# A change to a kernel

A Trainium2 kernel in raw Bass. Each change is traced through the code before it is run; then its result is given, and at the end why.

## The inputs

From the reference program:

~~~python
D_MODEL = 1024
BATCH = 1
SEQ = 256
DEPTH = 2
HEAD_DIM = 64
NSA_HEADS = 8
NSA_KV_HEADS = 2
NSA_GROUP = NSA_HEADS // NSA_KV_HEADS
MOBA_HEADS = 8
MIX_WIDTH = (NSA_HEADS + MOBA_HEADS) * HEAD_DIM
ROT_DIM = HEAD_DIM // 4
ROPE_THETA = 500000.0
CMP_LEN = 32
CMP_STRIDE = 16
CMP_HIDDEN = 256
SLC_BLOCK = 64
SLC_TOPN = 16
WINDOW = 512
MOBA_BLOCK = 256
MOBA_TOPK = 3
Q_BLOCK = 128
SLC_CHUNK = 128
MOBA_CHUNK = 32
D_FF = 2816
EPS = 1e-6
NEG = -1e30
FORCE_BONUS = 1e4
NSA_Q_COLS = NSA_HEADS * HEAD_DIM
NSA_KV_COLS = 3 * 2 * NSA_KV_HEADS * HEAD_DIM
NSA_GATE_COLS = NSA_HEADS * 3
MOBA_COLS = 3 * MOBA_HEADS * HEAD_DIM
IN_COLS = NSA_Q_COLS + NSA_KV_COLS + NSA_GATE_COLS + MOBA_COLS
A_HEADS = 8
IDX_HEADS = 4
IDX_DIM = 64
TOPK_MAX = 256
B_HEADS = 4
B_VDIM = 2 * HEAD_DIM
D_A = A_HEADS * HEAD_DIM
D_B = B_HEADS * B_VDIM
FFN_HIDDEN = -(-8 * D_MODEL // (3 * 256)) * 256
ROPE_THETA_2 = 10000.0
DENSE_Q_BLOCK = 128
SPARSE_Q_BLOCK = 32
POS_OFFSET_MAX = 4096
def setup_inputs(seed=0):
    out = dict(first_inputs(seed))
    for name, value in second_inputs(seed + 1).items():
        if name != "x":
            out[name + "_2"] = value
    return out
def setup_inputs(seed=0):
    import zlib
    import numpy as np
    out = dict(_drawn_inputs(seed))
    spreads = {}
    factors = {'pos_ck': 4.485,
     'norm_ffn2': 2.704,
     'a_q_norm_2': 8.0,
     'a_k_norm_2': 8.0,
     'idx_k_norm_2': 3.909,
     'b_q_norm_2': 6.398,
     'b_k_norm_2': 6.788,
     'b_subln_2': 3.718,
     'ffn_norm_2': 2.725}
    for name, (base, spread) in spreads.items():
        noise = np.random.default_rng([zlib.crc32(name.encode()), seed]).standard_normal(out[name].shape)
        drawn = base * np.exp(spread * noise) if base else spread * noise
        out[name] = __import__('jax').numpy.asarray(drawn.astype(out[name].dtype))
    for name, factor in factors.items():
        out[name] = (out[name] * factor).astype(out[name].dtype)
    return out
~~~

## The kernel

This version passes the check below. Parts that the changes do not touch are left out, as marked.

~~~python
import math
from contextlib import ExitStack
import concourse.bass as bass
from concourse import mybir
import numpy as np
ALU = mybir.AluOpType
ACT = mybir.ActivationFunctionType
AX = mybir.AxisListType
F32 = mybir.dt.float32
F32R = mybir.dt.float32r
I32 = mybir.dt.int32
P = 128
# ... lines 13 to 15 left out
KC = DM // P
# ... lines 17 to 24 left out
SLOTS = 4
UNIT = 2048
# ... lines 27 to 40 left out
P2_UP = P2_WIN + 2 * len(WIN2)
# ... lines 42 to 44 left out
GAIN_FFN1, GAIN_MIX, GAIN_FFN2, GAIN_ATTN, GAIN_FFN, GAIN_FINAL = (2 * KC * k for k in range(6))
# ... lines 46 to 68 left out
def build(nc, I, out):
    L = DEPTH
    with ExitStack() as ctx:
        def sb(name, shape, dt=F32):
            return ctx.enter_context(nc.sbuf_tensor(name, shape, dt))
        def sem(name):
            return ctx.enter_context(nc.semaphore(name))
        raw = sb("raw", [P, SLOTS, UNIT])
        w_hi = sb("w_hi", [P, SLOTS, UNIT], F32R)
        w_lo = sb("w_lo", [P, SLOTS, UNIT], F32R)
# ... lines 79 to 81 left out
        aT_hi, aT_lo = aT[:, 0], aT[:, 1]
# ... lines 83 to 110 left out
        ident = sb("ident", [P, P])
# ... lines 112 to 117 left out
        gain_cols = sb("gain_cols", [P, 88])
# ... lines 119 to 169 left out
        ps = ctx.enter_context(nc.psum_tensor("ps", [P, 8, 512], F32))
        loaded = [sem(f"loaded{s}") for s in range(SLOTS)]
        units_hi = sem("units_hi")
        units_split = sem("units_split")
        units_used = sem("units_used")
        rope_loaded = sem("rope_loaded")
        x_loaded = [sem(f"x_loaded{k}") for k in range(4)]
# ... lines 177 to 180 left out
        setup_loaded = sem("setup_loaded")
        final_gain_loaded = sem("final_gain_loaded")
        params1_loaded = sem("params1_loaded")
        params2_loaded = sem("params2_loaded")
        bias_loaded = sem("bias_loaded")
# ... lines 186 to 193 stand in the diff
        squares = sem("squares")
        mean_sq = sem("mean_sq")
        roots = sem("roots")
        rstd_ready = sem("rstd_ready")
        xn_ready = sem("xn_ready")
        stage_T = sem("stage_T")
        stage_hi = sem("stage_hi")
        stage_ready = sem("stage_ready")
# ... lines 202 to 307 left out
        ITEM2 = [8, 10, 0, 2, 4, 6, 11, 13, 15, 17]
        TBANK2 = [4, 5, 6, 7, 6, 7, 7, 7, 7, 7]
        NEGATED1, NEGATED2 = (6, 9, 10), (4, 5, 8, 9)
        PARTS = ((0, 0), (0, 1), (1, 0), (1, 1))
        FIRST_PARTS = ((0, 0), (1, 0), (0, 1), (1, 1))
        BANK1 = ((0, 1), (2, 3), (0, 1), (2, 3), (0, 1), (0, 1))
        STAGE_BANKS = (4, 5, 6, 7)
        STAGE_BANKS_FFN2 = (5, 6, 7, 2)
        TILE_BANKS = ((0, 4), (2, 6))
        OUT_BANKS1 = ((0, 3), (1, 4))
        BANK2 = ((0, 1), (2, 3), (0, 1), (2, 3), (0, 1), (3, 0), (1, 3), (0, 1), (3, 0), (1, 3), (0, 1))
        UP_BANKS = ((4, 5), (0, 1), (6, 7), (2, 3))
        STAGE_BANKS_YB = (None, 6, None, 7)
        STAGE_BANKS_UP = (4, 6, 5, 7)
        HEAD_NORMS = ((0, 1792, 64, 2), (1, 1860, 32, 3), (2, 2372, 48, 4), (3, 0, 0, 0), (5, 512, 16, 1))
        relu = xn[:, :, 0:384]
# ... lines 324 to 332 left out
        def _(sp):
            def load(st, p, pieces, it=0):
                sp.wait_ge(units_split, st.freed(p, it))
                assert len(pieces) == 2
                for dst, src in pieces:
                    sp.dma_start(dst, src).then_inc(loaded[st.slot(p)], 16)
            def rows_of(w, l, r0, n, c0, m):
                return w[bass.ds(l, 1), r0:r0 + n * P, c0:c0 + m].rearrange("a (c p) m -> p (a c) m", p=P)
            def slot4(st, p):
                return raw[:, st.slot(p), :].rearrange("p (c n) -> p c n", c=4)
            def slot2(st, p):
                return raw[:, st.slot(p), :].rearrange("p (c n) -> p c n", c=2)
            def ffn_loads(st, l, p0, wg, up_off, wu, wd, first=False):
# ... lines 346 to 353 left out
                for t in range(1 if first else 0, 3):
                    tile(t, p0 + 2 * t)
                    if first and t == 1:
# ... lines 357 to 370 left out
            def ffn1_half(j, h, signal):
                for k, w in enumerate((I["w_ffn1_gate"], I["w_ffn1_up"])):
                    r0 = 512 * j + 256 * h
                    sp.dma_start(raw[:, j, :].rearrange("p (c n) -> p c n", c=4)[:, 2 * h:2 * h + 2, 256 * k:256 * k + 256],
                                 w[0:1, r0:r0 + 256, 0:256].rearrange("a (c p) m -> p (a c) m", p=P))\
                        .then_inc(signal, 16)
            def first_x(n):
                i, g = FIRST_PARTS[n]
                sp.dma_start(x[:, i, 512 * g:512 * g + 512], I["x"][0, P * i:P * i + P, 512 * g:512 * g + 512])\
                    .then_inc(x_loaded[n], 16)
            first_x(0)
            ffn1_half(0, 0, half_loaded[0])
            ffn1_half(0, 1, loaded[0])
# ... lines 384 to 387 left out
            ffn1_half(1, 1, loaded[1])
# ... lines 389 to 461 left out
        def _(pool):
# ... lines 463 to 525 left out
            for l in range(L):
                def rotate2(c0, n, tabs, scale=None):
# ... lines 528 to 533 left out
                    if scale is not None:
                        pool.wait_ge(head_sq, scale[1])
# ... lines 536 to 541 left out
                    if scale is not None:
                        pool.wait_ge(head_scale, scale[1])
# ... lines 544 to 582 left out
        def _(act):
            def split(st, p, it=0, m=None, c=4):
                s = st.slot(p)
                act.wait_ge(loaded[s], st.loads(p, it))
                act.wait_ge(units_used, st.freed(p, it))
                src, dst = raw[:, s, :], w_hi[:, s, :]
                if m is not None:
                    src, dst = (a.rearrange("p (c n) -> p c n", c=c)[:, :, 0:m] for a in (src, dst))
                nc.scalar.activation(dst, src, ACT.Copy).then_inc(units_hi, 1)
# ... lines 592 to 601 left out
            def turned_in(st, S, gain, X, p, banks=STAGE_BANKS):
                stage(S, gain, PARTS[:2], banks=banks)
                square(X, 0)
                split(st, p + 2)
                stage(S, gain, PARTS[2:], first=2, banks=banks)
# ... lines 607 to 609 left out
            def stage(S, gain=None, parts=PARTS, first=0, banks=STAGE_BANKS):
                for n, (i, g) in enumerate(parts, first):
                    act.wait_ge(stage_T, S + (n + 1))
                    bank = ps[:, banks[2 * i + g], :].rearrange("p (c t) -> p c t", c=4)
                    tok = slice(P * i, P * i + P)
                    if gain is None:
                        o = nc.scalar.activation(aT_hi[:, 4 * g:4 * g + 4, tok], bank, ACT.Copy)
                    else:
                        for c in range(4):
                            o = nc.scalar.activation(aT_hi[:, 4 * g + c, tok], bank[:, c], ACT.Copy,
                                                     scale=gain_cols[:, gain + 4 * g + c:gain + 4 * g + c + 1])
                    o.then_inc(stage_hi, 1)
            def ffn(st, F, N, p0, nxt, aside=None):
                def tile(t, pt, it=0):
# ... lines 624 to 629 left out
                    nc.scalar.activation(sil[:, b % 2], ps[:, bg:bg + 2, SEQ:2 * SEQ], ACT.Copy).then_inc(gate_lo, 1)
# ... lines 631 to 634 left out
                    nc.scalar.activation(gg[:, b % 2], ps[:, bu:bu + 2, SEQ:2 * SEQ], ACT.Copy).then_inc(up_lo, 1)
                def first_tile():
                    root(N)
                    act.wait_ge(units_used, st.used(p0 + 1))
                    for i in range(2):
                        o = nc.scalar.activation(sil[:, 0, i], ps[:, i, 0:256], ACT.Silu, scale=rstd[:, i:i + 1])
                    o.then_inc(silu_done, 1)
                def first_keep():
                    act.wait_ge(g_T, F + 1)
                    nc.scalar.activation(gT_hi[:, 0:2, :], ps[:, 5, :].rearrange("p (c n) -> p c n", c=2), ACT.Copy)\
                        .then_inc(gT_hi_done, 1)
                def keep(t, b):
# ... lines 647 to 650 left out
                    nc.scalar.activation(gT_hi[:, bass.ds(t * 2, 2), :], gg[:, b % 2], ACT.Copy).then_inc(gT_hi_done, 1)
# ... lines 652 to 660 left out
                nc.scalar.activation(ms[:, 0:1], ident[:, 0:1], ACT.Sqrt)
# ... lines 662 to 667 left out
            def tj(T, k, dst, bank, sign=1.0):
                act.wait_ge(tj_done, T + k + 1)
                nc.scalar.activation(dst, ps[:, bank, 0:dst.shape[1] * SEQ]
                                     .rearrange("p (c n) -> p c n", n=SEQ), ACT.Copy, scale=sign).then_inc(tj_act, 1)
            def rope():
                for n in range(2):
# ... lines 674 to 683 stand in the diff
            nc.scalar.activation(ms[:, 0:1], ident[:, 0:1], ACT.Copy)
            for l in range(L):
                st = stream1(l)
# ... lines 687 to 701 stand in the diff
                    split(st, 3)
                else:
                    turned_in(st, l * STAGES1, GAIN_FFN1 + l * KC, l * 3, P1_FFN1)
                ffn(st, l * 2, l * 3, P1_FFN1, [(st, P1_WIN), (st, P1_WIN + 1)], rope if l == 0 else None)
                act.wait_ge(gains_ready, 2)
                turned_in(st, l * STAGES1 + 4, GAIN_MIX + l * KC, l * 3 + 1, P1_WIN)
                T, J, O = l * TJ1, l * PAIRS1, l * 4
                def evac(n):
# ... lines 710 to 714 left out
                    nc.scalar.activation(dst, src, ACT.Copy, scale=rstd[:, 0:1]).then_inc(proj_act, 1)
                def item(k):
                    tj(T, k, tt1[:, ITEM1[k]:ITEM1[k] + 2, :], TBANK1[k], -1.0 if k in NEGATED1 else 1.0)
                def exps(k):
                    for e in range(2):
                        act.wait_ge(pair_masked, (J + k) * 4 + (2 * e + 2))
                        for i, (c, n) in enumerate(((0, P), (P, 2 * P))):
                            nc.scalar.activation(pair_p[:, k % 2, e, c:c + n], pair_p[:, k % 2, e, c:c + n], ACT.Exp,
                                                 bias=pair_max[:, k % 2, e, i:i + 1], scale=-1.0,
# ... lines 724 to 726 left out
                def probs_turned(k):
# ... lines 728 to 730 left out
                    nc.scalar.activation(pair_pT[k % 2][:, 0, :], ps[:, 6, 0:384], ACT.Copy).then_inc(pair_T_act, 1)
                def out_hi(n, bank, c0, m):
                    nc.scalar.activation(aT_hi[:, n:n + m // SEQ, :], ps[:, bank, c0:c0 + m]
                                         .rearrange("p (c t) -> p c t", t=SEQ), ACT.Copy).then_inc(outT_hi, 1)
# ... lines 735 to 743 left out
                for k, dst in enumerate((kflat, vflat)):
                    o = nc.scalar.activation(dst[:, 0:960].rearrange("p (c n) -> p c n", n=60)[:, :, 0:30],
                                             att[:, 992 + 480 * k:992 + 480 * k + 480]
                                             .rearrange("p (c n) -> p c n", n=30), ACT.Copy)
# ... lines 748 to 776 left out
                nc.scalar.activation(h1, ps[0:60, 1, :].rearrange("p (k n) -> p k n", k=2), ACT.Copy)\
# ... lines 778 to 790 left out
                nc.scalar.activation(flat_cex, flat_csc, ACT.Exp, scale=DH ** -0.5).then_inc(c_exp, 1)
# ... lines 792 to 797 left out
                nc.scalar.activation(pcT[:, 0:P], ps[:, 6, 384:512], ACT.Copy).then_inc(cT_ready_act, 1)
# ... lines 799 to 821 left out
            for l in range(L):
                st = stream2(l)
                B = l * STAGES2 + STAGES1 * L
# ... lines 825 to 851 left out
                def evac_half(n, i):
# ... lines 853 to 857 left out
                    nc.scalar.activation(proj2[:, i, c0:c0 + m], ps[:, BANK2[n][i], 0:m], ACT.Copy,
                                         scale=rstd[:, i:i + 1]).then_inc(tile_done if i else proj_act, 1)
# ... lines 860 to 896 left out
                def probs_turned(k):
# ... lines 898 to 900 left out
                    nc.scalar.activation(pair_pT[k % 2][:, 0, :], ps[:, 6, 0:384], ACT.Copy).then_inc(pair_T_act, 1)
# ... lines 902 to 906 left out
                def sparse_hi(h):
                    act.wait_ge(pair_out, J + (2 * h + 6))
                    nc.scalar.activation(ya_hi[:, 2 * h:2 * h + 2, :],
                                         ps[:, 2 + h, :].rearrange("p (c t) -> p c t", t=SEQ), ACT.Copy)\
                        .then_inc(outT_hi, 1)
                def diff_hi():
                    for i in range(2):
                        act.wait_ge(stage_T, B + (5 + i))
                        nc.scalar.activation(yb_hi[:, :, P * i:P * i + P],
                                             ps[:, 6 + i, :].rearrange("p (c t) -> p c t", c=4), ACT.Copy)\
                            .then_inc(stage_hi, 1)
# ... lines 918 to 926 left out
                if l == 0:
                    for i in range(2):
                        nc.scalar.activation(x[:, i, :], xn[:, i, :], ACT.Copy, scale=rstd[:, 2 + i:3 + i])\
# ... lines 930 to 988 left out
                probs_turned(5)
                act.wait_ge(yb_ms, l + 1)
                nc.scalar.activation(ms[:, 0:8], ms[:, 0:8], ACT.Sqrt).then_inc(yb_root, 1)
                exps(6)
                sparse_hi(0)
# ... lines 994 to 1001 stand in the diff
                gate(GATES2 + DM)
                split(st, P2_UP + 3)
                sparse_hi(1)
                act.wait_ge(tile_done, W + 11)
                gate(GATES2)
                split(st, P2_OUT)
                stage(B + 6, parts=((0, 0), (1, 0)), banks=STAGE_BANKS_UP)
                split(st, P2_OUT + 1)
                split(st, P2_OUT + 2)
                stage(B + 6, parts=((0, 1), (1, 1)), first=2, banks=STAGE_BANKS_UP)
# ... lines 1012 to 1018 left out
        def _(dve):
            V = nc.vector
            def split(st, p, it=0, m=None, c=4):
                s = st.slot(p)
                dve.wait_ge(units_hi, st.index(p, it) + 1)
                a, h, o = raw[:, s, :], w_hi[:, s, :].bitcast(F32), w_lo[:, s, :]
                if m is not None:
                    a, h, o = (v.rearrange("p (c n) -> p c n", c=c)[:, :, 0:m] for v in (a, h, o))
                V.tensor_tensor(o, a, h, ALU.subtract).then_inc(units_split, 1)
# ... lines 1028 to 1042 left out
            def stage(S, gain=None, parts=PARTS, first=0, banks=STAGE_BANKS):
                for n, (i, g) in enumerate(parts, first):
                    dve.wait_ge(stage_hi, S + (n + 1))
                    bank = ps[:, banks[2 * i + g], :].rearrange("p (c t) -> p c t", c=4)
                    tok = slice(P * i, P * i + P)
                    hi = aT_hi[:, 4 * g:4 * g + 4, tok].bitcast(F32)
                    if gain is None:
                        o = V.tensor_tensor(aT_lo[:, 4 * g:4 * g + 4, tok], bank, hi, ALU.subtract)
                    else:
                        for c in range(4):
                            o = V.scalar_tensor_tensor(aT_lo[:, 4 * g + c, tok], bank[:, c],
                                                       gain_cols[:, gain + 4 * g + c:gain + 4 * g + c + 1], hi[:, c],
                                                       ALU.mult, ALU.subtract)
                    o.then_inc(stage_ready, 1)
            def residual(st, R, p_last, scale, S=None, gain=None, src=((0, 1), (2, 3)), banks=STAGE_BANKS,
                         final=False, last=False):
                for i in range(2):
# ... lines 1060 to 1063 left out
                    for n in range(2):
# ... lines 1065 to 1071 left out
                        o = V.scalar_tensor_tensor(xs, ps[:, src[i][n], :],
                                                   sum_scale[:, i:i + 1] if scale is None else scale,
# ... lines 1074 to 1079 left out
                    if i == 0 and S is not None:
                        stage(S, gain, PARTS[:2], banks=banks)
            def turned_in(st, S, gain, p, banks=STAGE_BANKS):
                split(st, p + 2)
                stage(S, gain, PARTS[2:], first=2, banks=banks)
                split(st, p + 3)
            def ffn(st, F, R, N, p0, nxt, scale=0.5, S=None, gain=None, final=False, aside=None, last=False):
# ... lines 1087 to 1106 left out
                def first_tile():
                    norm(N)
                    for i in range(2):
                        o = V.tensor_scalar(rstd_diag[:, P * i:P * i + P], ident[:, :], rstd[:, i:i + 1], None, ALU.mult)
                    o.then_inc(diag_ready, 1)
                    V.tensor_scalar(sum_scale[:, :], rstd[:, 0:2], scale, None, ALU.mult)
# ... lines 1113 to 1117 left out
                def keep(t, b):
# ... lines 1119 to 1123 left out
                    V.tensor_tensor(gT_lo[:, bass.ds(t * 2, 2), :], g, gT_hi[:, bass.ds(t * 2, 2), :].bitcast(F32),
                                    ALU.subtract).then_inc(gT_ready, 1)
# ... lines 1126 to 1143 left out
            dve.sem_inc(units_split, SLOTS)
# ... lines 1145 to 1150 left out
            def rope():
# ... lines 1152 to 1159 left out
                for n, (turn, shift) in enumerate(((0.25, math.pi / 2), (0.0, 0.0))):
# ... lines 1161 to 1165 left out
                    V.tensor_scalar(turns, turns, MAGIC, None, ALU.subtract)
# ... lines 1167 to 1176 left out
            def other_gains():
                dve.wait_ge(consts_ready, 1)
                V.tensor_tensor(fold[:, :], ident[0:60, 0:30], ident[0:60, 30:60], ALU.add).then_inc(fold_ready, 1)
                dve.wait_ge(setup_loaded, 16 * 7)
                dve.wait_ge(gains_T, 2)
                V.tensor_copy(gain_cols[:, 2 * KC:88], ps[:, 6, 0:88 - 2 * KC])
                V.drain()
                V.tensor_tensor(gain_cols[:, GAIN_ATTN:GAIN_ATTN + KC], gain_cols[:, GAIN_ATTN:GAIN_ATTN + KC],
# ... lines 1185 to 1195 stand in the diff
            for l in range(L):
# ... lines 1197 to 1217 stand in the diff
                ffn(st, l * 2, l * 3, l * 3, P1_FFN1, [(st, P1_WIN), (st, P1_WIN + 1)],
                    S=l * STAGES1 + 4, gain=GAIN_MIX + l * KC, aside=other_gains if l == 0 else None)
                turned_in(st, l * STAGES1 + 4, GAIN_MIX + l * KC, P1_WIN)
                for t in (kflat, vflat):
                    V.memset(t[:, 960:1028].bitcast(F32), 0.0)
# ... lines 1223 to 1232 left out
                def flatten(k):
                    dve.wait_ge(tj_done, T + k + 1)
                    src = ps[:, TBANK1[k], :].rearrange("p (g t) -> p g t", g=2)
                    for g in range(2):
                        for j in range(2):
                            q = slice(DH * j, DH * j + DH)
# ... lines 1239 to 1245 left out
                def masked(k):
                    dve.wait_ge(pair_scores, J + (k + 1))
                    if k >= 2:
                        dve.wait_ge(pair_T, (J + k) * 2 - 2)
                    dve.sem_inc(wait_over, 1)
                    for e in range(2):
                        for i, (c, n) in enumerate(((0, P), (P, 2 * P))):
                            V.tensor_tensor_reduce(out=pair_p[:, k % 2, e, c:c + n], in0=ps[:, 4 + e, c:c + n],
                                                   in1=causal[:, c:c + n], scale=DH ** -0.5, scalar=3.0e38,
                                                   op0=ALU.add, op1=ALU.min, accum_out=pair_max[:, k % 2, e, i:i + 1])\
                                .then_inc(pair_masked, 1)
                def probs(k):
                    dve.wait_ge(pair_exp, (J + k) * 2 + 2)
                    V.reciprocal(factor[:, 2 * (k % 2):2 * (k % 2) + 2, :], sums[:, 2 * (k % 2):2 * (k % 2) + 2, :])
                    V.drain()
                    gates = pair1(k)[3]
                    if k < SCALED1:
                        f = pair_factor[:, k % 2, :, :]
                        assert gates[1] - gates[0] == 12
                        V.tensor_tensor(f, f, gates1[:, :, gates[0]:gates[0] + 13:12].rearrange("p i e -> p e i"), ALU.mult)\
                            .then_inc(pair_factors, 1)
                        return
                    for e in range(2):
                        for i, (c, n) in enumerate(((0, P), (P, 2 * P))):
                            q = pair_p[:, k % 2, e, c:c + n]
                            f = pair_factor[:, k % 2, e, i:i + 1]
                            if gates is None:
                                o = V.tensor_scalar(q, q, f, None, ALU.mult)
                            else:
                                o = V.tensor_scalar(q, q, f, gates1[:, i, gates[e]:gates[e] + 1], ALU.mult, ALU.mult)
                    o.then_inc(pair_probs, 1)
# ... lines 1277 to 1281 left out
                def out_lo(part, n, bank, c0, m):
                    dve.wait_ge(outT_hi, O + (part + 1))
                    V.tensor_tensor(aT_lo[:, n:n + m // SEQ, :], ps[:, bank, c0:c0 + m]
                                    .rearrange("p (c t) -> p c t", t=SEQ),
                                    aT_hi[:, n:n + m // SEQ, :].bitcast(F32), ALU.subtract).then_inc(outT_ready, 1)
# ... lines 1287 to 1315 left out
                masked(0)
                split(st, P1_CK + 1)
                probs(0)
                evac(3)
                masked(1)
                split(st, P1_CK + 2)
                probs(1)
                probs_turned(0)
                masked(2)
                split(st, P1_CK + 3)
                probs(2)
                probs_turned(1)
                masked(3)
                split(st, win1_unit(4))
                probs(3)
                probs_turned(2)
                masked(4)
                split(st, win1_unit(4) + 1)
                probs(4)
                probs_turned(3)
                masked(5)
                split(st, win1_unit(5))
                probs_turned(4)
                probs(5)
# ... lines 1340 to 1344 left out
                masked(6)
# ... lines 1346 to 1353 left out
                probs(6)
# ... lines 1355 to 1362 left out
                V.tensor_tensor(flat_csc, flat_csc, lanes(cmp_max[:, :], 16), ALU.subtract).then_inc(cs_shifted, 1)
# ... lines 1364 to 1380 left out
                masked(7)
                probs_turned(6)
                split(st, P1_OUT)
                probs(7)
                item(7)
                dve.wait_ge(c_T, l + 1)
                V.tensor_copy(pcT[:, P:2 * P], ps[:, 7, 384:512]).then_inc(cT_ready_dve, 1)
                item(9)
# ... lines 1389 to 1402 stand in the diff
                split(st, P1_OUT + 2)
                probs_turned(10)
                probs(11)
                moba_lo(0)
                probs_turned(11)
# ... lines 1408 to 1415 left out
                ffn(st, l * 2 + 1, l * 3 + 2, l * 3 + 2, P1_FFN2, [(after, 0, 0, m), (after, 1, 0, m)],
                    S=(l + 1) * STAGES1, gain=GAIN_FFN1 + (l + 1) * KC if l + 1 < L else GAIN_ATTN,
                    final=l + 1 == L)
            for l in range(L):
                st = stream2(l)
                B = l * STAGES2 + STAGES1 * L
                N = l * 2 + 6
                if l == 0:
                    stage(B, GAIN_ATTN, PARTS[2:], first=2)
# ... lines 1425 to 1427 left out
                else:
                    stage(B, GAIN_ATTN + l * KC, PARTS[2:], first=2)
# ... lines 1430 to 1469 left out
                def index_score(h):
                    dve.wait_ge(idx_relu, l * 4 + h + 1)
                    for i, (c, n) in enumerate(((0, P), (P, 2 * P))):
                        V.scalar_tensor_tensor(score[:, c:c + n], relu[:, h % 2, c:c + n], iw[:, i, h:h + 1],
                                               (causal if h == 0 else score)[:, c:c + n], ALU.mult,
                                               ALU.subtract if h == 0 else ALU.add)
# ... lines 1476 to 1485 left out
                def masked(k):
                    dve.wait_ge(pair_scores, J + (k + 1))
                    if k >= 2:
                        dve.wait_ge(pair_T, (J + k) * 2 - 2)
                    dve.sem_inc(wait_over, 1)
                    for e in range(2):
                        for i, (c, n) in enumerate(((0, P), (P, 2 * P))):
                            V.tensor_tensor_reduce(out=pair_p[:, k % 2, e, c:c + n], in0=ps[:, 4 + e, c:c + n],
                                                   in1=(causal if k < 4 else score)[:, c:c + n], scale=DH ** -0.5,
                                                   scalar=3.0e38, op0=ALU.add, op1=ALU.min,
                                                   accum_out=pair_max[:, k % 2, e, i:i + 1]).then_inc(pair_masked, 1)
                def probs(k):
                    dve.wait_ge(pair_exp, (J + k) * 2 + 2)
                    V.reciprocal(factor[:, 2 * (k % 2):2 * (k % 2) + 2, :], sums[:, 2 * (k % 2):2 * (k % 2) + 2, :])
                    V.drain()
                    for i, (c, n) in enumerate(((0, P), (P, 2 * P))):
                        p0, p1 = (pair_p[:, k % 2, e, c:c + n] for e in range(2))
                        f0, f1 = (pair_factor[:, k % 2, e, i:i + 1] for e in range(2))
                        if k < 4:
                            V.tensor_scalar(p1, p1, f1, lam[:, 2:3], ALU.mult, ALU.mult)
                        else:
                            V.tensor_scalar(p1, p1, f1, None, ALU.mult)
                            o = V.tensor_scalar(p0, p0, f0, None, ALU.mult)
                    if k < 4:
                        V.drain()
                        for i, (c, n) in enumerate(((0, P), (P, 2 * P))):
                            p0, p1 = (pair_p[:, k % 2, e, c:c + n] for e in range(2))
                            o = V.scalar_tensor_tensor(p0, p0, pair_factor[:, k % 2, 0, i:i + 1], p1, ALU.mult, ALU.add)
                    o.then_inc(pair_probs, 1)
# ... lines 1515 to 1519 left out
                def sparse_lo(h):
                    dve.wait_ge(outT_hi, O + (h + 1))
                    V.tensor_tensor(ya_lo[:, 2 * h:2 * h + 2, :], ps[:, 2 + h, :].rearrange("p (c t) -> p c t", t=SEQ),
                                    ya_hi[:, 2 * h:2 * h + 2, :].bitcast(F32), ALU.subtract).then_inc(outT_ready, 1)
                def diff_lo():
                    for i in range(2):
                        dve.wait_ge(stage_hi, B + (5 + i))
                        V.tensor_tensor(yb_lo[:, :, P * i:P * i + P], ps[:, 6 + i, :].rearrange("p (c t) -> p c t", c=4),
                                        yb_hi[:, :, P * i:P * i + P].bitcast(F32), ALU.subtract).then_inc(stage_ready, 1)
# ... lines 1529 to 1532 left out
                def up_b(n):
                    dve.wait_ge(units_used, st.used(P2_UP + 2 * n))
# ... lines 1535 to 1537 left out
                def up_a(n, i):
# ... lines 1539 to 1541 left out
                    else:
                        dve.wait_ge(units_used, st.used(P2_UP + 2 * n + 1))
# ... lines 1544 to 1574 left out
                masked(0)
                head_scales(3)
                dve.wait_ge(lam_exp, l + 1)
                V.tensor_tensor(lam[:, 2:3], lam[:, 1:2], lam[:, 0:1], ALU.subtract)
                V.drain()
                V.tensor_tensor(lam[:, 2:3], lam[:, 2:3], par2[:, 704:705], ALU.subtract)
                V.drain()
                probs(0)
                win_split(6, 0)
                masked(1)
                win_split(6, 1)
                probs(1)
                best(1)
                split(st, P2_WIN + 14)
                masked(2)
                head_sums(4)
                item(7)
                probs(2)
# ... lines 1593 to 1595 left out
                masked(3)
                best(2)
                probs(3)
# ... lines 1599 to 1608 left out
                masked(4)
                split(st, P2_WIN + 17)
                probs(4)
# ... lines 1612 to 1616 left out
                masked(5)
                gate(8, 0)
                probs(5)
# ... lines 1620 to 1627 left out
                masked(6)
# ... lines 1629 to 1631 left out
                probs(6)
                gate(9, 0)
                split(st, P2_UP)
                sparse_lo(0)
                gate(9, 1)
# ... lines 1637 to 1645 stand in the diff
                sparse_lo(1)
                split(st, P2_UP + 3)
                up_b(0)
                split(st, P2_OUT)
                up_a(0, 0)
                up_a(0, 1)
                stage(B + 6, parts=((0, 0), (1, 0)), banks=STAGE_BANKS_UP)
# ... lines 1653 to 1656 left out
                stage(B + 6, parts=((0, 1), (1, 1)), first=2, banks=STAGE_BANKS_UP)
# ... lines 1658 to 1667 left out
                ffn(st, l + 4, l * 2 + 7, l * 2 + 7, P2_FFN, [] if last else [(after, 0, 0, m), (after, 1, 0, m)],
                    scale=1.0, S=None if last else B + STAGES2, gain=None if last else GAIN_ATTN + (l + 1) * KC,
                    last=last)
        @block.tensor
        def _(pe):
# ... lines 1673 to 1677 left out
            def split_ready(st, p, it=0):
                pe.wait_ge(units_split, st.index(p, it) + (1 + SLOTS))
            def turned(src, i, g, banks=STAGE_BANKS):
                for c in range(4):
                    o = nc.tensor.transpose(ps[:, banks[2 * i + g], P * c:P * c + P],
                                            src[:, i, P * (4 * g + c):P * (4 * g + c) + P], ident[:, :])
                o.then_inc(stage_T, 1)
            def stage(src, ready, n, i, banks=STAGE_BANKS):
                pe.wait_ge(ready, n * 2 + (i + 1))
                turned(src, i, 0, banks)
                turned(src, i, 1, banks)
            def second_half(src, ready, n, banks=STAGE_BANKS):
                return lambda j, k: stage(src, ready, n, 1, banks) if (j, k) == (0, 2) else None
            def full_k(st, S, pt, it, banks, m, beside=None, before=None, half=None):
                for j, i in ((0, 0), (0, 1), (1, 0), (1, 1)) if S is None else ((0, 0), (1, 0), (0, 1), (1, 1)):
# ... lines 1693 to 1697 left out
                    if S is not None:
                        pe.wait_ge(stage_ready, S + (1 + 2 * i + j))
                    for c in range(4):
                        k = 4 * j + c
                        o = three(ps[:, banks[i], 0:m], aT_hi[:, k, P * i:P * i + P], aT_lo[:, k, P * i:P * i + P],
                                  w_hi[:, st.slot(p), 512 * c:512 * c + m], w_lo[:, st.slot(p), 512 * c:512 * c + m],
# ... lines 1704 to 1709 left out
                            beside(j, 4 * i + c)
            def first_turned(n):
                pe.wait_ge(x_loaded[n], 16)
                turned(x, *FIRST_PARTS[n])
            def first_tile(st):
# ... lines 1715 to 1723 stand in the diff
                                  w_hi[:, st.slot(j), 512 * c:512 * c + 512], w_lo[:, st.slot(j), 512 * c:512 * c + 512],
                                  k == 0, k == KC - 1)
                        if i == 1 and c == 3:
                            o.then_inc(units_used, 1)
                        if (n, c) == (0, 0):
                            first_turned(1)
                        elif (n, c) == (0, 3):
                            first_turned(2)
                        elif (n, c) == (1, 3):
                            first_turned(3)
            def wide(st, p, u, src_hi, src_lo, k0, order=(0, 1), between=None, late=None):
                split_ready(st, p)
                for i in order:
                    if between is not None and i == order[1]:
                        between()
                    for n in range(2):
                        for c in range(2):
# ... lines 1741 to 1744 left out
                            o = three(ps[:, 2 * i + n, :], src_hi[:, k, P * i:P * i + P],
                                      src_lo[:, k, P * i:P * i + P], w_hi[:, st.slot(p), w:w + 512],
                                      w_lo[:, st.slot(p), w:w + 512], u == 0 and c == 0, False)
                o.then_inc(units_used, 1)
            def wide_pair(st, p, src_hi, src_lo, k0, ready, late):
                for i in range(2):
                    for d in range(2):
# ... lines 1752 to 1754 left out
                        for n in range(2):
                            for c in range(2):
# ... lines 1757 to 1760 left out
                                o = three(ps[:, 2 * i + n, :], src_hi[:, k, P * i:P * i + P],
                                          src_lo[:, k, P * i:P * i + P], w_hi[:, st.slot(p + d), w:w + 512],
                                          w_lo[:, st.slot(p + d), w:w + 512], False, d == 1 and c == 1)
# ... lines 1764 to 1769 left out
            def ffn(st, F, S, p0, X, nxt=None, banks=STAGE_BANKS, aside=None):
                def turned_tile(t, pt, it=0):
                    b = pt // 2 - p0 // 2
                    for j in range(2):
# ... lines 1774 to 1777 left out
                        for n in range(4):
# ... lines 1779 to 1782 left out
                            for c in range(4):
                                k, w = 4 * j + c, 512 * c + P * n
                                wh, wl = w_hi[:, st.slot(p), w:w + P], w_lo[:, st.slot(p), w:w + P]
                                M(o, wh, aT[:, :, k, :], start=k == 0, stop=False, skip_group_check=True)
                                r = M(o[:, 0], wl, aT_hi[:, k, :], start=False, stop=k == KC - 1, skip_group_check=True)
# ... lines 1788 to 1799 left out
                for c in range(2):
                    for i in range(2):
                        o = nc.tensor.transpose(ps[:, 5, SEQ * c + P * i:SEQ * c + P * i + P],
                                                gg[:, 0, i, P * c:P * c + P], ident[:, :])
# ... lines 1804 to 1815 left out
                wide_pair(st, p0 + U_UP + U_DOWN - 2, gT_hi, gT_lo, 2 * (U_DOWN - 2),
                          lambda i, d: pe.wait_ge(gT_ready, F * FT + (U_DOWN - 1 + d)) if i == 0 else None,
                          (lambda: stage(x, x_ready, nxt, 0)) if nxt is not None else None)
            def tjobs(T, ks, jobs, src, tbank=lambda k: 4 + k % 4):
                for k in ks:
                    for e, c0 in enumerate(jobs[k]):
                        for i in range(2):
# ... lines 1823 to 1828 left out
                            o = nc.tensor.transpose(ps[:, tbank(k), SEQ * e + P * i:SEQ * e + P * i + P],
                                                    block_in, ident[:, :])
                    o.then_inc(tj_done, 1)
            pe.sem_inc(units_used, SLOTS)
            def busy(n):
                for _ in range(n):
                    nc.tensor.transpose(ps[:, 3, 0:P], ident[:, :], ident[:, :])
            pe.wait_ge(ident_ready, 1)
            busy(8)
# ... lines 1838 to 1844 stand in the diff
                    pe.wait_ge(setup_loaded, 16 * 7)
                    nc.tensor.transpose(ps[:, 6, 0:88 - 2 * KC], gain_rows[:, :], ident[0:88 - 2 * KC, 0:88 - 2 * KC])\
                        .then_inc(gains_T, 1)
                ffn(st, l * 2, l * STAGES1, P1_FFN1, l * 3, l * 3 + 1, aside=other_gains if l == 0 else None)
                T, J, O, W = l * TJ1, l * PAIRS1, l * 4, l * 6
# ... lines 1850 to 1854 left out
                def pair_qk(k):
# ... lines 1856 to 1858 left out
                    for i, (c, n) in enumerate(((0, P), (P, 2 * P))):
                        for e in range(2):
                            q = slice(DH * e, DH * e + DH)
# ... lines 1862 to 1864 left out
                def pair_turn(k):
# ... lines 1866 to 1872 left out
                    for e in range(2):
                        for n in range(3):
                            o = nc.tensor.transpose(ps[:, 6 + e, P * n:P * n + P],
                                                    pair_p[:, k % 2, e, P * n:P * n + P], ident[:, :])
                        o.then_inc(pair_T, 1)
                def pair_pv(k):
# ... lines 1879 to 1881 left out
                    first = k in (0, 4, 8, 10)
                    for t, (c, n) in enumerate(((0, 2 * P), (2 * P, P))):
                        for e in range(2):
                            o = M(ps[DH * e:DH * e + DH, bank, c0 + 2 * P - n:c0 + 2 * P],
                                  proj1[:, t, v0[e]:v0[e] + DH], pair_pT[k % 2][:, e, c:c + n],
                                  start=first and t == 0, stop=t == 1 and k >= 8, skip_group_check=True)
# ... lines 1888 to 1891 left out
                def beside_kv(j, k):
                    if (j, k) == (0, 2):
                        stage(x, x_ready, l * 3 + 1, 1)
                        pe.wait_ge(params1_loaded, (l + 1) * 80)
                        pe.sem_inc(wait_over, 1)
                        nc.tensor.transpose(ps[:, 3, 0:32], pos_rows[:, :], ident[0:32, 0:32]).then_inc(pos_T, 1)
# ... lines 1898 to 2096 left out
            for l in range(L):
                st = stream2(l)
                T, W, A, D = l * TJ2 + TJ1 * L, l * 11, l * 5 + 10, l * 5 + 12
                B, J, O = l * STAGES2 + STAGES1 * L, l * PAIRS2 + PAIRS1 * L, l * 2 + 4 * L
# ... lines 2101 to 2140 left out
                def pair_turn(k):
# ... lines 2142 to 2146 left out
                    if k == 7:
                        pe.wait_ge(stage_ready, B + 6)
# ... lines 2149 to 2272 left out
                first = second_half(x, x_ready, 6 if l == 0 else l * 2 + 7)
# ... lines 2274 to 2292 left out
                def diff_ready(i, c):
                    if c == 0:
                        pe.wait_ge(stage_ready, B + (5 + i))
# ... lines 2296 to 2319 left out
                def second():
                    pe.wait_ge(xn_ready, l * 4 + 3)
                    turned(xn, 0, 1, STAGE_BANKS_UP)
                    pe.wait_ge(stage_ready, B + 8)
# ... lines 2324 to 2326 left out
                pe.wait_ge(stage_ready, B + 7)
# ... lines 2328 to 2330 left out
                wide_pair(st, P2_OUT + U_OUT - 2, aT_hi, aT_lo, 2 * (U_OUT - 2),
                          lambda i, d: pe.wait_ge(stage_ready, B + (9 + i)),
# ... lines 2333 to 2362 left out
~~~

## The check

Each version is built for the chip and then run in the instruction-level simulator with its race detector on. The run must end, and the outputs must be finite and agree with the reference within bounds. A version can fail by a data race, a semaphore race, a deadlock, NaN or inf, wrong values, a read of memory that it has not written, or a refusal by the build. The simulator fills memory that was never written with NaN and refuses most reads of bytes that still belong to an earlier tile.

## Change 1, to the kernel above

~~~diff
--- before.py
+++ after.py
@@ -186,8 +186,10 @@
         x_stored = sem("x_stored")
         consts_ready = sem("consts_ready")
         gains_T = sem("gains_T")
+        first_hi = sem("first_hi")
+        quarter_hi = sem("quarter_hi")
+        quarter_split = sem("quarter_split")
         half_hi = sem("half_hi")
-        half_split = sem("half_split")
         gains_ready = sem("gains_ready")
         x_ready = sem("x_ready")
         final_scaled = sem("final_scaled")
@@ -674,10 +676,24 @@
                     act.wait_ge(rope_arg, n + 1)
                     nc.scalar.activation(cs2[:, n, :, :], rope_tmp[:, 64 * n:64 * n + 64].rearrange("p (i f) -> p i f", i=2),
                                          ACT.Sin).then_inc(rope_sin, 1)
-            def first_half(j, h):
+            def first_stage(n):
+                act.wait_ge(stage_T, n + 1)
+                i, g = FIRST_PARTS[n]
+                for c in range(4):
+                    nc.scalar.activation(aT_hi[:, 4 * g + c, P * i:P * i + P],
+                                         ps[:, STAGE_BANKS[2 * i + g], P * c:P * c + P], ACT.Copy,
+                                         scale=gain_cols[:, GAIN_FFN1 + 4 * g + c:GAIN_FFN1 + 4 * g + c + 1])\
+                        .then_inc(stage_hi if c == 3 else first_hi, 1)
+            def first_quarters(j, h):
                 act.wait_ge(loaded[j] if h else half_loaded[j], 32)
-                part = slice(1024 * h, 1024 * h + 1024)
-                nc.scalar.activation(w_hi[:, j, part], raw[:, j, part], ACT.Copy).then_inc(units_hi if h else half_hi, 1)
+                for c in (2 * h, 2 * h + 1):
+                    part = slice(512 * c, 512 * c + 512)
+                    nc.scalar.activation(w_hi[:, j, part], raw[:, j, part], ACT.Copy)\
+                        .then_inc(units_hi if c == 3 else quarter_hi, 1)
+            def third_unit():
+                act.wait_ge(loaded[2], 32)
+                nc.scalar.activation(w_hi[:, 2, 0:1024], raw[:, 2, 0:1024], ACT.Copy).then_inc(half_hi, 1)
+                nc.scalar.activation(w_hi[:, 2, 1024:2048], raw[:, 2, 1024:2048], ACT.Copy).then_inc(units_hi, 1)
             act.dma_start(first_rows[:, :], I["norm_ffn1"].rearrange("l (c p) -> (l c) p", p=P))\
                 .then_inc(first_gains_loaded, 16)
             act.wait_ge(ident_ready, 1)
@@ -687,15 +703,15 @@
                 after = stream1(l + 1) if l + 1 < L else stream2(0)
                 if l == 0:
                     act.wait_ge(gains_ready, 1)
-                    stage(0, GAIN_FFN1, FIRST_PARTS[:1])
-                    first_half(0, 0)
-                    first_half(0, 1)
-                    stage(0, GAIN_FFN1, FIRST_PARTS[1:2], first=1)
-                    first_half(1, 0)
-                    stage(0, GAIN_FFN1, FIRST_PARTS[2:3], first=2)
-                    first_half(1, 1)
-                    stage(0, GAIN_FFN1, FIRST_PARTS[3:], first=3)
-                    split(st, 2)
+                    first_stage(0)
+                    first_quarters(0, 0)
+                    first_quarters(0, 1)
+                    first_stage(1)
+                    first_stage(2)
+                    first_quarters(1, 0)
+                    first_quarters(1, 1)
+                    first_stage(3)
+                    third_unit()
                     square(0, 0)
                     square(0, 1)
                     squared()
@@ -994,8 +1010,8 @@
                 split(st, P2_UP)
                 probs_turned(6)
                 exps(7)
+                diff_hi()
                 split(st, P2_UP + 1)
-                diff_hi()
                 split(st, P2_UP + 2)
                 probs_turned(7)
                 act.wait_ge(tile_done, W + 9)
@@ -1185,11 +1201,33 @@
                                 gain_cols[:, GAIN_FINAL:GAIN_FINAL + KC], ALU.mult).then_inc(gains_ready, 1)
                 V.drain()
                 rope()
-            def first_half(j, h):
-                dve.wait_ge(units_hi if h else half_hi, j + 1)
-                part = slice(1024 * h, 1024 * h + 1024)
-                V.tensor_tensor(w_lo[:, j, part], raw[:, j, part], w_hi[:, j, part].bitcast(F32), ALU.subtract)\
-                    .then_inc(units_split if h else half_split, 1)
+            def first_stage(n):
+                i, g = FIRST_PARTS[n]
+                for c in range(4):
+                    if c == 3:
+                        dve.wait_ge(stage_hi, n + 1)
+                    else:
+                        dve.wait_ge(first_hi, 3 * n + c + 1)
+                    o = V.scalar_tensor_tensor(aT_lo[:, 4 * g + c, P * i:P * i + P],
+                                               ps[:, STAGE_BANKS[2 * i + g], P * c:P * c + P],
+                                               gain_cols[:, GAIN_FFN1 + 4 * g + c:GAIN_FFN1 + 4 * g + c + 1],
+                                               aT_hi[:, 4 * g + c, P * i:P * i + P].bitcast(F32), ALU.mult, ALU.subtract)
+                o.then_inc(stage_ready, 1)
+            def first_quarters(j, h):
+                for c in (2 * h, 2 * h + 1):
+                    if c == 3:
+                        dve.wait_ge(units_hi, j + 1)
+                    else:
+                        dve.wait_ge(quarter_hi, 3 * j + c + 1)
+                    part = slice(512 * c, 512 * c + 512)
+                    V.tensor_tensor(w_lo[:, j, part], raw[:, j, part], w_hi[:, j, part].bitcast(F32), ALU.subtract)\
+                        .then_inc(units_split if c == 3 else quarter_split, 1)
+            def third_unit():
+                dve.wait_ge(half_hi, 1)
+                V.tensor_tensor(w_lo[:, 2, 0:1024], raw[:, 2, 0:1024], w_hi[:, 2, 0:1024].bitcast(F32), ALU.subtract)
+                dve.wait_ge(units_hi, 3)
+                V.tensor_tensor(w_lo[:, 2, 1024:2048], raw[:, 2, 1024:2048], w_hi[:, 2, 1024:2048].bitcast(F32),
+                                ALU.subtract).then_inc(units_split, 1)
             dve.wait_ge(gains_T, 1)
             V.tensor_copy(gain_cols[:, 0:2 * KC], ps[:, 0, 0:2 * KC]).then_inc(gains_ready, 1)
             V.drain()
@@ -1197,21 +1235,21 @@
                 st = stream1(l)
                 after = stream1(l + 1) if l + 1 < L else stream2(0)
                 if l == 0:
-                    stage(0, GAIN_FFN1, FIRST_PARTS[:1])
-                    first_half(0, 0)
-                    first_half(0, 1)
-                    stage(0, GAIN_FFN1, FIRST_PARTS[1:2], first=1)
-                    first_half(1, 0)
+                    first_stage(0)
+                    first_quarters(0, 0)
+                    first_quarters(0, 1)
+                    first_stage(1)
+                    first_stage(2)
+                    first_quarters(1, 0)
+                    first_quarters(1, 1)
                     dve.wait_ge(x_loaded[0], 16)
                     dve.wait_ge(x_loaded[2], 16)
                     dve.sem_inc(x_ready, 1)
-                    stage(0, GAIN_FFN1, FIRST_PARTS[2:3], first=2)
-                    first_half(1, 1)
+                    first_stage(3)
                     dve.wait_ge(x_loaded[1], 16)
                     dve.wait_ge(x_loaded[3], 16)
                     dve.sem_inc(x_ready, 1)
-                    stage(0, GAIN_FFN1, FIRST_PARTS[3:], first=3)
-                    split(st, 2)
+                    third_unit()
                     split(st, 3)
                 else:
                     turned_in(st, l * STAGES1, GAIN_FFN1 + l * KC, P1_FFN1)
@@ -1389,14 +1427,14 @@
                 probs_turned(7)
                 masked(8)
                 split(st, P1_OUT + 1)
-                probs(8)
                 out_lo(0, 0, 2, 0, 512)
                 out_lo(1, 2, 3, 0, 512)
+                probs(8)
+                masked(9)
                 evac(5)
-                masked(9)
                 probs_turned(8)
+                probs(9)
                 masked(10)
-                probs(9)
                 probs_turned(9)
                 probs(10)
                 masked(11)
@@ -1637,9 +1675,9 @@
                 probs_turned(6)
                 masked(7)
                 probs(7)
-                split(st, P2_UP + 1)
                 diff_lo()
                 gate(10, 0)
+                split(st, P2_UP + 1)
                 split(st, P2_UP + 2)
                 probs_turned(7)
                 gate(10, 1)
@@ -1715,9 +1753,9 @@
                 for n, (i, j) in enumerate(FIRST_PARTS):
                     pe.wait_ge(stage_ready, n + 1)
                     for c in range(4):
-                        if i == 0 and c == 0:
-                            pe.wait_ge(half_split, j + 1)
-                        if i == 0 and c == 2:
+                        if i == 0 and c < 3:
+                            pe.wait_ge(quarter_split, 3 * j + c + 1)
+                        if i == 0 and c == 3:
                             split_ready(st, j)
                         k = 4 * j + c
                         o = three(ps[:, i, :], aT_hi[:, k, P * i:P * i + P], aT_lo[:, k, P * i:P * i + P],
@@ -1838,7 +1876,7 @@
             pe.wait_ge(first_gains_loaded, 16)
             nc.tensor.transpose(ps[:, 0, 0:2 * KC], first_rows[:, :], ident[0:2 * KC, 0:2 * KC]).then_inc(gains_T, 1)
             first_turned(0)
-            busy(24)
+            busy(22)
             for l in range(L):
                 st = stream1(l)
                 def other_gains():
~~~

### Trace

1. The hunks, in order.
- Semaphores: adds `first_hi`, `quarter_hi`, `quarter_split`; drops `half_split`; `half_hi` is reused.
- ACT helpers: `first_half` becomes `first_quarters` (512-wide parts of `w_hi` slots 0, 1); new `first_stage` (reads `ps` banks 4 to 7, writes `aT_hi`, one increment per 128 columns); new `third_unit` (slot 2 in halves).
- ACT order for l == 0: `first_stage(2)` moves before unit 1.
- ACT second stack: `diff_hi()` moves before `split(st, P2_UP + 1)`.
- DVE helpers: the same three, writing `aT_lo` and `w_lo`.
- DVE order for l == 0: as on ACT; the `x_ready` increments move.
- DVE first stack: `probs(8)`, `masked(9)`, `evac(5)`, `probs(9)`, `masked(10)` reordered (banks 2 to 5, `pair_p`).
- DVE second stack: `split(st, P2_UP + 1)` moves after `gate(10, 0)`.
- PE `first_tile`: waits on `quarter_split`, and `split_ready` at c == 3.
- `busy(24)` becomes `busy(22)` on bank 3.

2. Counts for the weight quarters. ACT increments `quarter_hi` for c = 0, 1, 2: unit 0 gives 1, 2, 3 and unit 1 gives 4, 5, 6. The DVE waits `3 * j + c + 1`: 1, 2, 3, then 4, 5, 6. At c == 3 ACT increments `units_hi` to 1, then 2, and the DVE waits `j + 1`. `quarter_split` runs 1 to 6 the same way and PE waits the same expression. At c == 3 PE waits `units_split >= st.index(j) + 5`; the DVE starts it at `SLOTS` = 4 and adds one per unit, giving 5 and 6, which fits if `index(j)` is j (`index` is left out). Each value has one producing instruction.

3. SBUF ranges of the quarters. While the DVE reads `raw[:, j, part]` and `w_hi[:, j, part]` for quarter c, ACT writes `w_hi` for quarter c + 1: columns 512(c+1) onward, disjoint bytes in SBUF. `ffn1_half(j, h)` fills chunks `2 * h:2 * h + 2` of 512 columns with two DMAs of 16, so `act.wait_ge(..., 32)` covers both quarters. The DVE read of `raw` follows through `quarter_hi`. PE reads `w_hi` and `w_lo` at `512 * c` after `quarter_split` or `units_split` for that quarter.

4. `third_unit`. `loaded[2] >= 32` matches the two pieces of `load`. The old `split(st, 2)` also waited `units_used >= st.freed(2)`. Is a prior PE read of slot 2 now unguarded? Unit 2 is the first tenant of slot 2 of 4, and `pe.sem_inc(units_used, SLOTS)` pre-credits it, so no reader precedes the write. `half_hi` now has a single increment in the printed lines, waited at 1; `units_hi` reaches 3 on the second half. The first DVE subtraction carries no increment; its write is signalled only by the next DVE instruction's `units_split`, on a queue that the Trainium skill's PSUM page calls strict FIFO.

5. Does the new order deadlock? PE: `first_turned(0)` gives `stage_T` = 1; n = 0 needs `stage_ready` 1 and `quarter_split` 1; `first_turned(1)` follows (0, 0) and `first_turned(2)` follows (0, 3), which needs unit 0 only. ACT `first_stage(2)` waits `stage_T >= 3`, available once unit 0 is split, and unit 0 precedes it on both ACT and DVE. `first_turned(3)` follows (1, 3); n = 1 has i = 1 and waits only `stage_ready >= 2`. PE n = 2 (i = 0, j = 1) needs `stage_ready` 3 and quarters 4 to 6, which both engines issue before `first_stage(3)`. The chain has no cycle.

6. Counts for `first_stage`. `first_hi` takes 1, 2, 3 for n = 0, 4, 5, 6 for n = 1, up to 10, 11, 12 for n = 3, equal to `3 * n + c + 1`. `stage_hi` and `stage_ready` still gain one per part, 4 in all, so later stage constants hold.

7. PSUM banks in `first_stage`. `FIRST_PARTS` gives `STAGE_BANKS[2 * i + g]`: n = 0 bank 4, n = 1 bank 6, n = 2 bank 5, n = 3 bank 7. Both engines read `ps[:, bank, P * c:P * c + P]`, all 128 partitions, hence all four quadrants. In the old `stage`, `o.then_inc(stage_hi, 1)` hung on ACT's last read of the bank and the DVE waited `stage_hi` before its first read, so the two never shared a bank. Is that still so? For n = 0:
- ACT c = 0 reads bank 4 columns 0 to 127, `first_hi` = 1.
- The DVE passes `wait_ge(first_hi, 1)` and reads bank 4 columns 0 to 127.
- ACT c = 1 reads bank 4 columns 128 to 255 with no wait before it; the only ACT wait in the function is `stage_T` ahead of the loop.
- Likewise DVE c = 1 against ACT c = 2 and c = 3, and DVE c = 2 against ACT c = 3. Only DVE c = 3, behind `stage_hi`, is clear of ACT.

Nothing orders DVE c = 0 against ACT c = 1. The Trainium skill's page "PSUM — Partial Sum Buffer" states that two engines on one bank and quadrant at once collide, ScalarE read against VectorE read included and also at disjoint columns, and that guarding must be by bank, not by address. The per-column handshake guards by address. This is a bank conflict in bank 4, repeated in banks 6, 5 and 7.

8. The `x_ready` increments keep their `x_loaded` waits and their order, 1 after parts 0 and 2, 2 after parts 1 and 3; only their place shifts.

9. First-stack DVE reorder. `masked(9)` still follows `probs(8)` and writes `pair_p[:, 1]` after `pair_T >= (J + 9) * 2 - 2`. `probs(9)` now precedes `masked(10)`, the order used for k = 0 to 4, and needs `pair_exp` from `masked(9)`, issued earlier. `out_lo` before `probs(8)` needs `outT_hi` not to depend on `probs(8)`, and `masked(9)` before `evac(5)` needs `pair_scores` not to depend on that evacuation. The PE and ACT lines that decide both are left out.

10. Second-stack reorder. ACT and DVE both put the diff step ahead of unit `P2_UP + 1`. `diff_hi` waits `stage_T >= B + 5 + i`, and `diff_lo` waits `stage_hi` per bank 6 + i, so those two reads stay apart by bank. Whether PE needs that unit before the transposes or before `gate(10, 0)` lies in omitted lines. `busy(22)` writes bank 3 two times fewer and carries no semaphore.

11. Weighing. The counts of steps 2 and 6 agree and the opening sequence has no cycle. The unordered ACT and DVE reads of bank 4 in `first_stage(0)` exist on every schedule and come at the very start of layer 0, ahead of anything that steps 9 and 10 leave open. The forecast is a data race reported as a PSUM bank conflict; the remaining doubt is whether the detector flags a read against a read at disjoint columns.

Verdict before the run: it fails with a data race (chance of passing: 14 in 100).

### Result

The version failed with a data race.

~~~text
PsumBankConflict: PSUM bank conflict (core 0): DVE READ(ps) and the earlier Activation READ(ps) both use PSUM bank 4, partitions 0-31, and nothing orders them: the earlier instruction is Activation instruction #6 and engine DVE is only synchronized with Activation instructions through #3.
Prior Instruction I-1526 : ACT Activation out=[dt.float32r@aT_set+768:[[4096, 128], [1, 128]]] in=[dt.float32@ps_set+2432:[[4096, 128], [1, 128]], 0, dt.float32@gain_cols_set+3:[[88, 128], [1, 1]], 0] func=ActivationFunctionType.Copy  update:S[stage_hi]++1
Current Instruction I-3928 : DVE TensorScalarPtr wait:S[first_hi]>=1 out=[dt.float32r@aT_set+2048:[[4096, 128], [1, 128]]] in=[dt.float32@ps_set+2048:[[4096, 128], [1, 128]], dt.float32@gain_cols_set:[[88, 128], [1, 1]], dt.float32@aT_set:[[4096, 128], [1, 128]]] op0=AluOpType.mult reverse0=False op1=AluOpType.subtract reverse1=False apply_transpose=False is_tensor_scalar_addr=False is_scalar_tensor_tensor=True is_tensor_tensor_scan=False negate_second_output=False 
~~~

## Trying a fix

Step 7 found this fault. The message is its n = 0 case: the DVE read at ps+2048, released by `first_hi` >= 1, meets the ACT read at ps+2432, instruction #6 and column block c = 3, in bank 4. The DVE must await `stage_hi` before touching each bank.

~~~diff
--- before.py
+++ after.py
@@ -187,5 +187,4 @@
         consts_ready = sem("consts_ready")
         gains_T = sem("gains_T")
-        first_hi = sem("first_hi")
         quarter_hi = sem("quarter_hi")
         quarter_split = sem("quarter_split")
@@ -681,8 +680,8 @@
                 i, g = FIRST_PARTS[n]
                 for c in range(4):
-                    nc.scalar.activation(aT_hi[:, 4 * g + c, P * i:P * i + P],
-                                         ps[:, STAGE_BANKS[2 * i + g], P * c:P * c + P], ACT.Copy,
-                                         scale=gain_cols[:, GAIN_FFN1 + 4 * g + c:GAIN_FFN1 + 4 * g + c + 1])\
-                        .then_inc(stage_hi if c == 3 else first_hi, 1)
+                    o = nc.scalar.activation(aT_hi[:, 4 * g + c, P * i:P * i + P],
+                                             ps[:, STAGE_BANKS[2 * i + g], P * c:P * c + P], ACT.Copy,
+                                             scale=gain_cols[:, GAIN_FFN1 + 4 * g + c:GAIN_FFN1 + 4 * g + c + 1])
+                o.then_inc(stage_hi, 1)
             def first_quarters(j, h):
                 act.wait_ge(loaded[j] if h else half_loaded[j], 32)
@@ -1204,9 +1203,6 @@
             def first_stage(n):
                 i, g = FIRST_PARTS[n]
+                dve.wait_ge(stage_hi, n + 1)
                 for c in range(4):
-                    if c == 3:
-                        dve.wait_ge(stage_hi, n + 1)
-                    else:
-                        dve.wait_ge(first_hi, 3 * n + c + 1)
                     o = V.scalar_tensor_tensor(aT_lo[:, 4 * g + c, P * i:P * i + P],
                                                ps[:, STAGE_BANKS[2 * i + g], P * c:P * c + P],
~~~

ACT's last read of a bank now carries the only increment, and the DVE waits for it before its first read, for all four parts in banks 4, 6, 5 and 7. `stage_hi` and `stage_ready` keep their totals of 4, and the opening order still has no cycle. The quarter handshakes touch SBUF only and stay. The remaining risk is that the DVE and ACT reorders in both stacks, which rest on left-out waits, hide a second fault. Chance of passing: 85 in 100.

The patched version passed the check.

The pass confirms that the bank conflict is gone and that the check finds no second fault; the patched version was not run on a chip. The patch cures the fault. It gives up the per-column overlap of `first_stage` in all four parts, which is again the order of `stage`. The quarters of units 0 and 1, the halves of unit 2 and the reorders stay; no run tested them alone.

## Why change 1 failed

The rule comes from the Trainium skill's page "PSUM — Partial Sum Buffer": two engines must not use one bank and quadrant at once, even when both read disjoint columns.

The old `stage` was protected by a single `stage_hi` increment on ACT's last read of the bank, which the DVE awaited first.

By that page a chip raises `PSUM_COLLISION`, status 1004, when the two reads meet in time, and colliding reads mostly return wrong data (not run).

The trace in hindsight. Step 7 decided it. It led with DVE c = 0 against ACT c = 1; the message names c = 0 against c = 3, unordered for the same reason. Step 11's doubt is settled: the detector flags a read against a read at disjoint columns. Steps 2 and 4 rested on left-out lines (`index`, `freed`, the load of slot 2), and steps 9 and 10 left deadlock open on omitted lines. The patched version keeps the lines those steps examine, which clears them in the simulator only. The trace named no second fault. Step 1's list of banks 2 to 5 for the first-stack reorder leaves out `evac(5)`, whose printed entry in `BANK1` is banks 0 and 1; the failure did not turn on it.

To carry over. When a change makes a handshake between two engines over a PSUM tile finer, check every pair of their accesses to one bank and quadrant. It is enough that the increment that the second engine waits for hangs on the first engine's last access there or on a later compute instruction of that engine, or that each later access of the first engine waits for the second engine's. Disjoint columns and read-only access do not separate two engines in one bank and quadrant.
